# A change to a kernel

A Trainium2 kernel in raw Bass for eight cores. Each change is traced through the code before it is run; then its result is given, and at the end why.

## The inputs

From the reference program:

~~~python
D_MODEL = 1024
BATCH = 4
SEQ = 4096
DEPTH = 1
CHUNK = 64
Q_BLOCK = 128
N_HEADS = 8
HEAD_DIM = 64
V_DIM = 2 * HEAD_DIM
QK_WIDTH = N_HEADS * 2 * HEAD_DIM
ATTN_WIDTH = N_HEADS * V_DIM
CONV_CH = D_MODEL
CONV_WIDTH = 31
D_FF = 4 * D_MODEL
ROPE_THETA = 10000.0
LN_EPS = 1e-5
DEEPNORM_ALPHA = (2.0 * DEPTH) ** 0.25
DEEPNORM_BETA = (8.0 * DEPTH) ** -0.25
SPLIT_SIZES = (QK_WIDTH, QK_WIDTH, ATTN_WIDTH, 2 * CONV_CH, 2 * D_MODEL)
SPLIT_POINTS = tuple(int(v) for v in np.cumsum(SPLIT_SIZES)[:-1])
def setup_inputs(seed: int = 0) -> dict:
    key = jax.random.key(seed)
    ks = jax.random.split(key, 32)
    L, D = DEPTH, D_MODEL
    f32 = jnp.float32
    def nrm(k, shape, scale):
        return jax.random.normal(k, shape, f32) * scale
    x = jax.random.normal(ks[0], (BATCH, SEQ, D), f32)
    offset = jax.random.randint(ks[1], (BATCH, 1), 0, 1024, dtype=jnp.int32)
    positions = (offset + jnp.arange(SEQ, dtype=jnp.int32)[None, :]).astype(jnp.int32)
    s_in = D ** -0.5
    w_q = nrm(ks[2], (L, D, QK_WIDTH), s_in)
    w_k = nrm(ks[3], (L, D, QK_WIDTH), s_in)
    w_v = nrm(ks[4], (L, D, ATTN_WIDTH), s_in * DEEPNORM_BETA)
    w_glu = nrm(ks[5], (L, D, 2 * CONV_CH), s_in)
    w_gate = nrm(ks[6], (L, D, 2 * D), s_in)
    w_in = jnp.concatenate([w_q, w_k, w_v, w_glu, w_gate], axis=-1)
    return {
        "x": x,
        "positions": positions,
        "w_in": w_in,
        "b_glu": nrm(ks[7], (L, 2 * CONV_CH), 0.02),
        "b_gate": nrm(ks[8], (L, 2 * D), 0.02),
        "lambda_q1": nrm(ks[9], (L, HEAD_DIM), 0.1),
        "lambda_k1": nrm(ks[10], (L, HEAD_DIM), 0.1),
        "lambda_q2": nrm(ks[11], (L, HEAD_DIM), 0.1),
        "lambda_k2": nrm(ks[12], (L, HEAD_DIM), 0.1),
        "subln_g": 1.0 + nrm(ks[13], (L, V_DIM), 0.02),
        "dw_kernel": nrm(ks[14], (L, CONV_WIDTH, CONV_CH), CONV_WIDTH ** -0.5),
        "dw_bias": nrm(ks[15], (L, CONV_CH), 0.02),
        "conv_ln_g": 1.0 + nrm(ks[16], (L, CONV_CH), 0.02),
        "conv_ln_b": nrm(ks[17], (L, CONV_CH), 0.02),
        "w_pw2": nrm(ks[18], (L, CONV_CH, D), CONV_CH ** -0.5 * DEEPNORM_BETA),
        "b_pw2": nrm(ks[19], (L, D), 0.02),
        "w_out": nrm(ks[20], (L, D, D), D ** -0.5 * DEEPNORM_BETA),
        "ln1_g": 1.0 + nrm(ks[21], (L, D), 0.02),
        "ln1_b": nrm(ks[22], (L, D), 0.02),
        "w_ff1": nrm(ks[23], (L, D, D_FF), D ** -0.5),
        "w_ff2": nrm(ks[24], (L, D_FF, D), D_FF ** -0.5 * DEEPNORM_BETA),
        "ln2_g": 1.0 + nrm(ks[25], (L, D), 0.02),
        "ln2_b": nrm(ks[26], (L, D), 0.02),
    }
~~~

## The kernel

This version passes the check below. Parts that the changes do not touch are left out, as marked.

~~~python
import math
import numpy as np
from contextlib import ExitStack
import concourse.bass as bass
import concourse.mybir as mybir
from concourse.bass_utils import run_bass_kernel_spmd
F32 = mybir.dt.float32
BF16 = mybir.dt.bfloat16
I32 = mybir.dt.int32
AF = mybir.ActivationFunctionType
ALU = mybir.AluOpType
AX = mybir.AxisListType
D = 1024
KC = 8
SEQ = 4096
NB = 32
NO = 16
H = 8
TOK = 2048
LN_EPS = 1e-5
ALPHA = 2.0 ** 0.25
LAM_INIT = 0.8 - 0.6 * math.exp(0.0)
NPV = 312
NPR = 4480
PI = math.pi
NRB = 4
class Chain:
    def __init__(self, eng, sem):
        self.eng, self.sem, self.n = eng, sem, 0
    def mark(self, ins):
        ins.then_inc(self.sem, 1)
        self.n += 1
    def hold(self):
        self.eng.wait_ge(self.sem, self.n)
class Batch:
    def __init__(self, h, j, kind, slots, first, last, n, n_kind):
        self.h, self.j, self.kind, self.slots = h, j, kind, slots
        self.first, self.last = first, last
        self.n, self.n_kind = n, n_kind
        self.buf = n % 2
        self.jj = h * NO + j
def make_batches():
    heads, n, n_reg, n_own = [], 0, 0, 0
    for h in range(H):
        out = []
        for j in range(NO):
            cuts = [("r", list(range(s, min(s + 4, 2 * j)))) for s in range(0, 2 * j, 4)] + [("s", [2 * j, 2 * j + 1])]
            for i, (kind, slots) in enumerate(cuts):
                out.append(Batch(h, j, kind, slots, i == 0, i == len(cuts) - 1, n, n_reg if kind == "r" else n_own))
                n += 1
                if kind == "r":
                    n_reg += 1
                else:
                    n_own += 1
        heads.append(out)
    return heads
def attention_order(heads):
    order, pending = [], []
    def finish(keep):
        while len(pending) > keep:
            order.append(("finish",) + pending.pop(0))
    def proj(h, tb):
        order.append(("proj", h, tb))
        pending.append((h, tb))
    for tb in range(NB):
        proj(0, tb)
        finish(3)
    finish(0)
    for h in range(H):
        order.append(("load_qkv", h + 2))
        bs = heads[h]
        order.append(("qk", bs[0]))
        for i, b in enumerate(bs):
            order.append(("exp", b))
            if i + 1 < len(bs):
                order.append(("qk", bs[i + 1]))
            order.append(("pv", b))
            if b.first and h > 0:
                order.append(("att_t", h - 1, b.j))
            if b.first and h + 1 < H:
                finish(2)
                proj(h + 1, 2 * b.j)
            if b.last:
                order.append(("norm", b))
                if h + 1 < H:
                    finish(2)
                    proj(h + 1, 2 * b.j + 1)
        finish(0)
        if h > 0:
            order.append(("gates", h - 1))
        order.append(("head_end", h))
    for j in range(NO):
        order.append(("att_t", H - 1, j))
    order.append(("gates", H - 1))
    return order
class Prog:
    pass
def declare(nc, es):
    k = Prog()
    k.nc = nc
    dt = nc.dram_tensor
    k.xT = dt("xT", [D, SEQ], F32, kind="ExternalInput").ap()
    k.xhT = dt("xhT", [D, 512], F32, kind="ExternalInput").ap()
    k.xown = dt("xown", [TOK, D], F32, kind="ExternalInput").ap()
    k.pos_tm = dt("pos_tm", [128, NB], I32, kind="ExternalInput").ap()
    k.pos_blk = dt("pos_blk", [1, NB], I32, kind="ExternalInput").ap()
    k.w_in = dt("w_in", [D, 7168], F32, kind="ExternalInput").ap()
    k.w_pw2 = dt("w_pw2", [D, D], F32, kind="ExternalInput").ap()
    k.w_out = dt("w_out", [D, D], F32, kind="ExternalInput").ap()
    k.w_ff1 = dt("w_ff1", [D, 4096], F32, kind="ExternalInput").ap()
    k.w_ff2 = dt("w_ff2", [4096, D], F32, kind="ExternalInput").ap()
    k.pvec = dt("pvec", [128, NPV], F32, kind="ExternalInput").ap()
    k.prow = dt("prow", [1, NPR], F32, kind="ExternalInput").ap()
    k.ident_in = dt("ident", [128, 128], F32, kind="ExternalInput").ap()
    k.y = dt("y", [TOK, D], F32, kind="ExternalOutput").ap()
    def put(stack, name, shape, dtype):
        return stack.enter_context(nc.sbuf_tensor(name, shape, dtype))
    def pair(stack, name, shape, dtype, n=2):
        return [put(stack, "%s%d" % (name, i), shape, dtype) for i in range(n)]
    k.P8 = es.enter_context(nc.psum_tensor("P8", [128, 8, 512], F32))
    k.misc = k.P8[:, 7, :].bitcast(BF16)
    k.cm = put(es, "cm", [128, KC, TOK], BF16)
    k.pv = put(es, "pv", [128, NPV], F32)
    k.ident_f = put(es, "ident_f", [128, 128], F32)
    k.ident_b = put(es, "ident_b", [128, 128], BF16)
    k.ones_b = put(es, "ones_b", [128, 128], BF16)
    k.cst = put(es, "cst", [128, 8], F32)
    k.posi = put(es, "posi", [128, NB], I32)
    k.posbi = put(es, "posbi", [128, NB], I32)
    k.posf = put(es, "posf", [128, NB], F32)
    k.posbf = put(es, "posbf", [128, NB], F32)
    k.invf = put(es, "invf", [128, 32], F32)
    k.mb = put(es, "mb", [128, NO], F32)
    k.hv = put(es, "hv", [128, NO], F32)
    k.lamc = put(es, "lamc", [128, 8], F32)
    k.sg08 = put(es, "sg08", [128, 128], F32)
    ex = ExitStack()
    k.xT_bf = put(ex, "xT_bf", [128, KC, SEQ], BF16)
    k.cosT = put(ex, "cosT", [128, NB, 32], F32)
    k.sinT = put(ex, "sinT", [128, NB, 32], F32)
    k.xblk = [k.xT_bf[:, kk, :].rearrange("p (b t) -> p b t", t=128) for kk in range(KC)]
    eb = ExitStack()
    k.xh_bf = put(eb, "xh_bf", [128, KC, 512], BF16)
    eb1 = ExitStack()
    k.wgl = put(eb1, "wgl", [128, KC, 2048], BF16)
    k.diag = pair(eb1, "diag", [128, 31, 128], BF16)
    k.ubuf = pair(eb1, "ubuf", [128, NO, 160], BF16)
    k.sgb = pair(eb1, "sgb", [128, 512], F32)
    e0 = ExitStack()
    k.pr0 = put(e0, "pr0", [128, 384], F32)
    k.ang = put(e0, "ang", [128, NB, 32], F32)
    k.ang2 = put(e0, "ang2", [128, NB, 32], F32)
    k.angn = put(e0, "angn", [128, NB, 32], F32)
    k.angi = put(e0, "angi", [128, NB, 32], I32)
    k.lq = put(e0, "lq", [128, 128], F32)
    e0.close()
    eb1.close()
    eb2 = ExitStack()
    k.wpw = put(eb2, "wpw", [128, KC, D], BF16)
    k.ysq = pair(eb2, "ysq", [128, 512], BF16)
    k.mean = pair(eb2, "mean", [128, 512], F32)
    k.msq = pair(eb2, "msq", [128, 512], F32)
    k.rstd = pair(eb2, "rstd", [128, 512], F32)
    k.t1 = pair(eb2, "t1_", [128, 512], F32)
    k.zT = pair(eb2, "zT", [128, KC, 512], BF16)
    eb2.close()
    eb.close()
    ea = ExitStack()
    k.wqkv = pair(ea, "wqkv", [128, KC, 384], BF16)
    k.wg = put(ea, "wg", [128, KC, 256], BF16)
    k.KT = pair(ea, "KT", [128, SEQ], BF16)
    k.QT = pair(ea, "QT", [128, TOK], BF16)
    k.VX = pair(ea, "VX", [128, NB, 129], BF16)
    k.attT = put(ea, "attT", [128, TOK], BF16)
    k.PT = pair(ea, "PT", [128, 2, 512], BF16, 3)
    k.PTd = pair(ea, "PTd", [128, 2, 256], BF16)
    k.ra = pair(ea, "ra", [128, 256], F32, NRB)
    k.rb = pair(ea, "rb", [128, 256], F32, NRB)
    k.qk_tm = pair(ea, "qk_tm", [128, 256], BF16, NRB)
    k.Oc = pair(ea, "Oc", [128, 2, 132], F32)
    k.nst = pair(ea, "nst", [128, 8], F32)
    k.dd = pair(ea, "dd", [128, 128], F32)
    k.A16 = put(ea, "A16", [128, NO, 128], F32)
    k.ss16 = put(ea, "ss16", [128, 3, NO], F32)
    k.junk = put(ea, "junk", [128, 128], F32)
    k.att16 = put(ea, "att16", [128, NO, 128], BF16)
    k.sA = put(ea, "sA", [128, 512], F32)
    k.sC = put(ea, "sC", [128, 512], F32)
    ea.close()
    ex.close()
    et = ExitStack()
    k.pr = put(et, "pr", [128, 4096], F32)
    k.Wout = put(et, "Wout", [128, KC, D], BF16)
    k.W1 = pair(et, "W1_", [128, KC, 512], BF16)
    k.W2 = pair(et, "W2_", [128, 8, 512], BF16)
    k.xo = pair(et, "xo", [128, D], F32)
    k.r2 = put(et, "r2", [128, 4, D], F32)
    k.h1 = pair(et, "h1_", [128, 4, D], F32)
    k.h1b = put(et, "h1b", [128, D], BF16)
    k.h1T = put(et, "h1T", [128, KC, 512], BF16)
    k.hr = pair(et, "hr", [128, 512], F32)
    k.hidT = put(et, "hidT", [128, 32, 512], BF16)
    k.bst = pair(et, "bst", [128, 2, 6], F32)
    k.bmv = pair(et, "bmv", [128, 4], F32)
    et.close()
    k.s = {name: nc.alloc_semaphore(name) for name in (
        "d_init d_x d_xh d_wgl0 d_wgl1 d_wgl2 d_wgl3 d_wpw d_wqkv0 d_wqkv1 d_wg d_pr d_wout d_w10 d_w11 "
        "d_w20 d_w21 d_xo0 d_xo1 d_y0 d_y1 d_y2 d_y3 "
        "s_cst s_ang s_trig s_lam s_lexp s_consts "
        "s_glu s_sig s_u s_diag s_conv s_cm1 "
        "s_ysq s_stat s_norm s_sqrt s_t1 s_z s_pw2 s_cm2 "
        "s_ones s_proj s_rope s_qk s_miscq s_miscv s_score s_exp s_pv s_oc s_nrm s_hsq s_att16 "
        "s_gate s_sgA s_sgC s_merge "
        "s_mix s_res1 s_var s_std s_ln1 s_h1b s_tr s_h1T s_ff1 s_relu s_hid s_ff2 s_res2 s_ln2 "
        "s_dve").split()}
    return k
def own_tokens(k, kk, tg):
    return k.xblk[kk][:, 8 * tg + 1:8 * tg + 8:2, :]
def blocked(ap):
    return ap.rearrange("p (b t) -> p b t", t=128)
def misc_index(order):
    place = {}
    for item in order:
        if item[0] in ("finish", "att_t"):
            place[item] = len(place)
    return place
def program_sp(k):
    sp, s = k.nc.sync, k.s
    sp.dma_start(out=k.pv[:, :], in_=k.pvec[:, :]).then_inc(s["d_init"], 16)
    sp.dma_start(out=k.pr0[:, 0:128], in_=k.prow[0:1, 0:128].broadcast_to([128, 128])).then_inc(s["d_init"], 16)
    sp.dma_start(out=k.pr0[:, 128:384], in_=k.prow[0:1, 4224:4480].broadcast_to([128, 256])).then_inc(s["d_init"], 16)
    sp.dma_start(out=k.posi[:, :], in_=k.pos_tm[:, :]).then_inc(s["d_init"], 16)
    sp.dma_start(out=k.posbi[:, :], in_=k.pos_blk[0:1, :].broadcast_to([128, NB])).then_inc(s["d_init"], 16)
    sp.dma_start(out=k.ident_f[:, :], in_=k.ident_in[:, :]).then_inc(s["d_init"], 16)
    sp.wait_ge(s["s_merge"], 4 * H)
    sp.dma_start(out=k.pr[:, :], in_=k.prow[0:1, 128:4224].broadcast_to([128, 4096])).then_inc(s["d_pr"], 16)
    for tg in range(4):
        for tbl in range(4):
            tb = 4 * tg + tbl
            xs = tbl % 2
            if tb >= 2:
                sp.wait_ge(s["s_res1"], 2 * (tb - 1))
            sp.dma_start(out=k.xo[xs][:, :], in_=k.xown[tb * 128:(tb + 1) * 128, :]).then_inc(s["d_xo%d" % xs], 16)
        if tg > 0:
            store(k, tg - 1)
    store(k, 3)
    for tbl in range(4):
        sp.wait_ge(s["d_y%d" % tbl], 64)
def store(k, tg):
    sp, s = k.nc.sync, k.s
    for tbl in range(4):
        tb = 4 * tg + tbl
        sp.wait_ge(s["s_ln2"], tb + 1)
        sp.dma_start(out=k.y[tb * 128:(tb + 1) * 128, :], in_=k.r2[:, tbl, :]).then_inc(s["d_y%d" % tbl], 16)
def load_wgl(k, g4):
    k.nc.gpsimd.dma_start(
        out=k.wgl[:, :, g4 * 512:(g4 + 1) * 512],
        in_=k.w_in[:, 3072 + g4 * 512:3072 + (g4 + 1) * 512].rearrange("(k p) n -> p k n", p=128),
    ).then_inc(k.s["d_wgl%d" % g4], 16)
def load_wqkv(k, h):
    hb = h % 2
    for i, base in enumerate((0, 1024, 2048)):
        k.nc.gpsimd.dma_start(
            out=k.wqkv[hb][:, :, i * 128:(i + 1) * 128],
            in_=k.w_in[:, base + h * 128:base + (h + 1) * 128].rearrange("(k p) n -> p k n", p=128),
        ).then_inc(k.s["d_wqkv%d" % hb], 16)
def load_wg(k, h):
    for i, base in enumerate((5120, 6144)):
        k.nc.gpsimd.dma_start(
            out=k.wg[:, :, i * 128:(i + 1) * 128],
            in_=k.w_in[:, base + h * 128:base + (h + 1) * 128].rearrange("(k p) n -> p k n", p=128),
        ).then_inc(k.s["d_wg"], 16)
def load_w1(k, q):
    g, i = q % 8, q % 2
    k.nc.gpsimd.dma_start(
        out=k.W1[i][:, :, :], in_=k.w_ff1[:, g * 512:(g + 1) * 512].rearrange("(k p) n -> p k n", p=128),
    ).then_inc(k.s["d_w1%d" % i], 16)
def load_w2(k, q):
    hf, g8, i = (q % 8) // 4, q % 4, q % 2
    k.nc.gpsimd.dma_start(
        out=k.W2[i][:, :, :],
        in_=k.w_ff2[g8 * 1024:(g8 + 1) * 1024, hf * 512:(hf + 1) * 512].rearrange("(fl p) n -> p fl n", p=128),
    ).then_inc(k.s["d_w2%d" % i], 16)
def program_pool(k, order):
    po, s = k.nc.gpsimd, k.s
    po.dma_start(out=k.xh_bf[:, :, :], in_=k.xhT.rearrange("(k p) n -> p k n", p=128)).then_inc(s["d_xh"], 16)
    load_wgl(k, 0)
    load_wgl(k, 2)
    for kk in range(KC):
        for hf in range(2):
            po.dma_start(out=k.xT_bf[:, kk, hf * 2048:(hf + 1) * 2048],
                         in_=k.xT[kk * 128:(kk + 1) * 128, hf * 2048:(hf + 1) * 2048]).then_inc(s["d_x"], 16)
    load_wgl(k, 1)
    load_wgl(k, 3)
# ... lines 295 to 302 left out
    for hf in range(2):
        po.dma_start(out=k.wpw[:, :, hf * 512:(hf + 1) * 512],
                     in_=k.w_pw2[:, hf * 512:(hf + 1) * 512].rearrange("(k p) n -> p k n", p=128)
                     ).then_inc(s["d_wpw"], 16)
    po.wait_ge(s["s_cm1"], 32)
    for tg in range(4):
# ... lines 309 to 321 left out
    for item in order:
        if item[0] == "proj":
# ... lines 324 to 326 left out
            RA = k.ra[p % NRB][:, :].rearrange("p (c t d) -> p c t d", c=4, t=2)
            RB = k.rb[p % NRB][:, :].rearrange("p (c t d) -> p c t d", c=4, t=2)
            QK = k.qk_tm[p % NRB][:, :].rearrange("p (c t d) -> p c t d", c=4, t=2)
            po.wait_ge(s["s_rope"], p + 1)
            if p >= NRB:
                po.wait_ge(s["s_miscq"], k.fin_pe[p - NRB] + 1)
            po.tensor_tensor(out=QK[:, cs, 0, :], in0=RA[:, cs, 0, :], in1=RB[:, cs, 1, :], op=ALU.subtract)
            po.tensor_tensor(out=QK[:, cs, 1, :], in0=RB[:, cs, 0, :], in1=RA[:, cs, 1, :],
                             op=ALU.add).then_inc(s["s_qk"], 1)
        elif item[0] == "load_qkv" and item[1] < H:
            po.wait_ge(s["s_proj"], NB * (item[1] - 1))
            load_wqkv(k, item[1])
        elif item[0] == "gates" and item[1] + 1 < H:
            po.wait_ge(s["s_gate"], 8 * (item[1] + 1))
            load_wg(k, item[1] + 1)
    po.wait_ge(s["s_merge"], 4 * H)
    for hf in range(2):
        po.dma_start(out=k.Wout[:, :, hf * 512:(hf + 1) * 512],
                     in_=k.w_out[:, hf * 512:(hf + 1) * 512].rearrange("(k p) n -> p k n", p=128)
                     ).then_inc(s["d_wout"], 16)
    load_w1(k, 0)
    load_w1(k, 1)
    load_w2(k, 0)
    load_w2(k, 1)
    for tg in range(4):
# ... lines 352 to 361 left out
def program_pe(k, order):
    pe, s, P8 = k.nc.tensor, k.s, k.P8
    pe.wait_ge(s["d_xh"], 16)
    for c in range(KC):
        if c == 0:
            pe.wait_ge(s["d_wgl0"], 16)
            pe.wait_ge(s["d_wgl2"], 16)
        if c == 4:
            pe.wait_ge(s["d_wgl1"], 16)
            pe.wait_ge(s["d_wgl3"], 16)
        for grp in range(5):
            g = c * 5 + grp
            if g == 1:
                pe.wait_ge(s["d_x"], 256)
            if g >= 2:
                pe.wait_ge(s["s_u"], g - 1)
# ... lines 378 to 388 left out
        for tg in range(4):
# ... lines 390 to 395 left out
                               k.ubuf[c % 2][:, 4 * tg:4 * tg + 4, 2 + t:2 + t + 128], start=(t == 0), stop=(t == 30))
            mm.then_inc(s["s_conv"], 1)
    pe.wait_ge(s["s_cm1"], 32)
    def stats(tg):
        if tg >= 1:
            pe.wait_ge(s["s_norm"], tg)
        for c in range(KC):
            i = tg * KC + c
            pe.matmul(P8[:, 6, :], k.ones_b[:, :], k.cm[:, c, tg * 512:(tg + 1) * 512], start=(c == 0), stop=(c == KC - 1))
            pe.wait_ge(s["s_ysq"], i + 1)
            pe.matmul(P8[:, 7, :], k.ones_b[:, :], k.ysq[c % 2][:, :], start=(c == 0),
                      stop=(c == KC - 1)).then_inc(s["s_stat"], 1)
    stats(0)
    stats(1)
    for tg in range(4):
        if tg + 2 < 4:
            stats(tg + 2)
        if tg == 0:
            pe.wait_ge(s["d_wpw"], 32)
        pe.wait_ge(s["s_z"], 8 * tg + 8)
        for dc in range(KC):
            o = tg * KC + dc
            if o >= 2:
                pe.wait_ge(s["s_cm2"], o - 1)
            for c in range(KC):
                mm = pe.matmul(P8[:, o % 2, :], k.wpw[:, c, dc * 128:(dc + 1) * 128], k.zT[tg % 2][:, c, :],
                               start=(c == 0), stop=(c == KC - 1))
            mm.then_inc(s["s_pw2"], 1)
    place = misc_index(order)
    for i in range(2):
        pe.wait_ge(s["s_cm2"], 32)
    gated = 0
    for item in order:
        if item[0] == "proj":
            _, h, tb = item
            p = h * NB + tb
            c0 = 0 if tb % 2 else 128
            if tb == 0:
                pe.wait_ge(s["d_wqkv%d" % (h % 2)], 48 * (h // 2 + 1))
            if p >= 1:
                pe.wait_ge(s["s_rope"], p)
            for kk in range(KC):
                mm = pe.matmul(P8[:, 6, c0:384], k.xT_bf[:, kk, tb * 128:(tb + 1) * 128], k.wqkv[h % 2][:, kk, c0:384],
                               start=(kk == 0), stop=(kk == KC - 1))
            mm.then_inc(s["s_proj"], 1)
        elif item[0] == "finish":
            _, h, tb = item
            p = h * NB + tb
            pe.wait_ge(s["s_qk"], p + 1)
            if place[item] >= 1:
                pe.wait_ge(s["s_miscv"], place[item])
            mm = pe.transpose(k.misc[:, 0:128], k.qk_tm[p % NRB][:, 128:256], k.ident_b[:, :])
            if tb % 2:
                mm = pe.transpose(k.misc[:, 128:256], k.qk_tm[p % NRB][:, 0:128], k.ident_b[:, :])
            mm.then_inc(s["s_miscq"], 1)
        elif item[0] == "att_t":
            _, h, j = item
            pe.wait_ge(s["s_att16"], h * NO + j + 1)
            pe.wait_ge(s["s_miscv"], place[item])
            pe.transpose(k.misc[:, 256:384], k.att16[:, j, :], k.ident_b[:, :]).then_inc(s["s_miscq"], 1)
        elif item[0] == "qk":
            b = item[1]
            pe.wait_ge(s["s_miscv"], place[("finish", b.h, max(2 * b.j + 1, b.slots[-1]))] + 1)
            if b.n >= 2:
                pe.wait_ge(s["s_exp"], b.n - 1)
            if gated:
                pe.wait_ge(s["s_sgC"], 4 * gated)
            for c in range(2):
                for i, sl in enumerate(b.slots):
                    mm = pe.matmul(P8[:, 2 * b.buf + c, i * 128:(i + 1) * 128],
                                   k.KT[b.h % 2][64 * c:64 * c + 64, sl * 128:(sl + 1) * 128],
                                   k.QT[b.h % 2][64 * c:64 * c + 64, b.j * 128:(b.j + 1) * 128], start=True, stop=True)
            mm.then_inc(s["s_score"], 1)
        elif item[0] == "pv":
            b = item[1]
            pt = k.PT[b.n_kind % 3] if b.kind == "r" else k.PTd[b.n_kind % 2]
            pe.wait_ge(s["s_exp"], b.n + 1)
            if b.first and b.jj >= 2:
                pe.wait_ge(s["s_oc"], b.jj - 1)
            if b.n == 0:
                pe.wait_ge(s["s_ones"], 2)
            for c in range(2):
                for i, sl in enumerate(b.slots):
                    mm = pe.matmul(P8[:, 4 + b.jj % 2, c * 129:(c + 1) * 129], pt[:, c, i * 128:(i + 1) * 128],
                                   k.VX[b.h % 2][:, sl, 0:129], start=(b.first and c == 0 and i == 0), stop=False,
                                   skip_group_check=True)
            mm.then_inc(s["s_pv"], 1)
        elif item[0] == "gates":
            h = item[1]
            pe.wait_ge(s["d_wg"], 32 * (h + 1))
            pe.wait_ge(s["s_exp"], k.n_batches_to[min(h + 2, H)])
            for tg in range(4):
                if tg >= 2:
                    pe.wait_ge(s["s_sgC"], 4 * h + tg - 1)
                for half in range(2):
                    bank = P8[:, 2 * (tg % 2) + half, :]
                    for kk in range(KC):
                        mm = pe.matmul(blocked(bank), k.wg[:, kk, half * 128:(half + 1) * 128], own_tokens(k, kk, tg),
                                       start=(kk == 0), stop=(kk == KC - 1))
                    mm.then_inc(s["s_gate"], 1)
            gated = h + 1
    pe.wait_ge(s["d_wout"], 32)
    def mix(tg):
        for tbl in range(4):
            tb = 4 * tg + tbl
            for hf in range(2):
                i = 2 * tb + hf
                bank = P8[:, 4 + i % 4, :]
                if tg == 0:
                    pe.wait_ge(s["s_merge"], 4 * H)
                if i >= 4:
                    pe.wait_ge(s["s_res1"], i - 3)
                if tbl < 2 and tg >= 1:
                    pe.wait_ge(s["s_relu"], 32 * tg)
                    pe.wait_ge(s["s_h1T"], 4 * tg)
                for c in range(KC):
                    mm = pe.matmul(bank, k.cm[:, c, tb * 128:(tb + 1) * 128], k.Wout[:, c, hf * 512:(hf + 1) * 512],
                                   start=(c == 0), stop=(c == KC - 1))
                mm.then_inc(s["s_mix"], 1)
    def turn(tg):
        for tbl in range(4):
            tb = 4 * tg + tbl
            bank = P8[:, 6 + tbl % 2, :].bitcast(BF16)
            pe.wait_ge(s["s_h1b"], tb + 1)
            pe.wait_ge(s["s_res1"], 8 * tg + 8)
            if tbl >= 2:
                pe.wait_ge(s["s_h1T"], tb - 1)
            for c in range(KC):
                mm = pe.transpose(bank[:, c * 128:(c + 1) * 128], k.h1b[:, c * 128:(c + 1) * 128], k.ident_b[:, :])
            mm.then_inc(s["s_tr"], 1)
    def ff1(tg):
        pe.wait_ge(s["s_h1T"], 4 * tg + 4)
        pe.wait_ge(s["s_res1"], 8 * tg + 8)
        for f in range(32):
            n, q = tg * 32 + f, tg * 8 + f // 4
            if f % 4 == 0:
                pe.wait_ge(s["d_w1%d" % (q % 2)], 16 * (q // 2 + 1))
            if n >= 2:
                pe.wait_ge(s["s_relu"], n - 1)
            for c in range(KC):
                mm = pe.matmul(P8[:, 4 + f % 2, :], k.W1[q % 2][:, c, (f % 4) * 128:(f % 4 + 1) * 128], k.h1T[:, c, :],
                               start=(c == 0), stop=(c == KC - 1))
            mm.then_inc(s["s_ff1"], 1)
    def ff2(tg, hf):
        for g8 in range(4):
            q = tg * 8 + hf * 4 + g8
            pe.wait_ge(s["d_w2%d" % (q % 2)], 16 * (q // 2 + 1))
            pe.wait_ge(s["s_hid"], 32 * tg + 8 * g8 + 8)
            if g8 == 0 and q >= 8:
                pe.wait_ge(s["s_res2"], 4 * (q // 4))
            if g8 == 0 and q == 4:
                pe.wait_ge(s["s_res2"], 4)
            for tbl in range(4):
                for fl in range(8):
                    mm = pe.matmul(P8[:, tbl, :], k.hidT[:, 8 * g8 + fl, tbl * 128:(tbl + 1) * 128], k.W2[q % 2][:, fl, :],
                                   start=(g8 == 0 and fl == 0), stop=(g8 == 3 and fl == 7))
            mm.then_inc(s["s_ff2"], 1)
    mix(0)
    turn(0)
    for tg in range(4):
# ... lines 556 to 562 left out
def program_act(k, order):
    ac, s, P8, cst, pv = k.nc.scalar, k.s, k.P8, k.cst, k.pv
# ... lines 565 to 570 left out
    ac.activation(out=k.lamc[:, 2:4], in_=k.lamc[:, 0:2], func=AF.Exp, bias=cst[:, 0:1],
                  scale=1.0).then_inc(s["s_lexp"], 1)
    ac.wait_ge(s["d_init"], 96)
    ac.wait_ge(s["s_consts"], 1)
    for c in range(KC):
# ... lines 576 to 582 left out
        for tg in range(4):
# ... lines 584 to 587 left out
    def norm(tg):
        ac.wait_ge(s["s_norm"], tg + 1)
        ac.activation(out=k.msq[tg % 2][:, :], in_=k.msq[tg % 2][:, :], func=AF.Sqrt, bias=cst[:, 2:3],
                      scale=1.0).then_inc(s["s_sqrt"], 1)
        if tg >= 2:
            ac.wait_ge(s["s_pw2"], 8 * (tg - 1))
        for c in range(KC):
            i = tg * KC + c
            ac.wait_ge(s["s_t1"], i + 1)
            ac.activation(out=k.zT[tg % 2][:, c, :], in_=k.t1[c % 2][:, :], func=AF.Silu, bias=pv[:, 48 + c:49 + c],
                          scale=pv[:, 40 + c:41 + c]).then_inc(s["s_z"], 1)
    norm(0)
    for tg in range(4):
# ... lines 601 to 608 left out
    for item in order:
        if item[0] == "exp":
# ... lines 611 to 619 left out
            else:
# ... lines 621 to 628 left out
                ac.activation(out=pt[64:128, :, 192:256], in_=st[64:128, :, 192:256], func=AF.Exp,
                              bias=cst[64:128, 0:1], scale=0.125).then_inc(s["s_exp"], 1)
        elif item[0] == "norm":
            b = item[1]
            ac.wait_ge(s["s_pv"], b.n + 1)
            if b.jj >= 2:
                ac.wait_ge(s["s_nrm"], b.jj - 1)
            ac.copy(out=k.Oc[b.jj % 2][:, :, 0:129],
                    in_=P8[:, 4 + b.jj % 2, 0:258].rearrange("p (c v) -> p c v", c=2)).then_inc(s["s_oc"], 1)
        elif item[0] == "gates":
            h = item[1]
            for tg in range(4):
                ac.wait_ge(s["s_gate"], 8 * h + 2 * tg + 1)
                if h + tg:
                    ac.wait_ge(s["s_merge"], 4 * h + tg)
                ac.activation(out=k.sA[:, :], in_=P8[:, 2 * (tg % 2), :], func=AF.Sigmoid, bias=pv[:, 16 + h:17 + h],
                              scale=1.0).then_inc(s["s_sgA"], 1)
                ac.wait_ge(s["s_gate"], 8 * h + 2 * tg + 2)
                ac.activation(out=k.sC[:, :], in_=P8[:, 2 * (tg % 2) + 1, :], func=AF.Sigmoid, bias=pv[:, 24 + h:25 + h],
                              scale=1.0).then_inc(s["s_sgC"], 1)
        elif item[0] == "head_end":
            h = item[1]
            ac.wait_ge(s["s_nrm"], NO * (h + 1))
            ac.activation(out=k.ss16[:, 1, :], in_=k.ss16[:, 0, :], func=AF.Sqrt, bias=cst[:, 2:3],
                          scale=1.0 / 128.0).then_inc(s["s_hsq"], 1)
    ac.wait_ge(s["s_merge"], 4 * H)
    def std(n):
        ac.wait_ge(s["s_var"], n + 1)
        ac.activation(out=k.bmv[n % 2][:, 2:3], in_=k.bmv[n % 2][:, 1:2], func=AF.Sqrt, bias=cst[:, 2:3],
                      scale=1.0).then_inc(s["s_std"], 1)
    def turn(tg):
        for tbl in range(4):
            tb = 4 * tg + tbl
            ac.wait_ge(s["s_ln1"], tb + 1)
            if tb >= 1:
                ac.wait_ge(s["s_tr"], tb)
            ac.copy(out=k.h1b[:, :], in_=k.h1[tg % 2][:, tbl, :]).then_inc(s["s_h1b"], 1)
            ac.wait_ge(s["s_tr"], tb + 1)
            if tg >= 1 and tbl == 0:
                ac.wait_ge(s["s_ff1"], 32 * tg)
            ac.copy(out=k.h1T[:, :, tbl * 128:(tbl + 1) * 128],
                    in_=P8[:, 6 + tbl % 2, :].bitcast(BF16).rearrange("p (c t) -> p c t", t=128)).then_inc(s["s_h1T"], 1)
# ... lines 671 to 673 left out
    for tg in range(4):
# ... lines 675 to 687 left out
def program_dve(k, order):
    ve, s, P8, pv = k.nc.vector, k.s, k.P8, k.pv
    own = Chain(ve, s["s_dve"])
    ve.wait_ge(s["s_cst"], 1)
    ve.wait_ge(s["d_init"], 96)
    ve.tensor_copy(out=k.ident_b[:, :], in_=k.ident_f[:, :])
    ve.tensor_copy(out=k.posf[:, :], in_=k.posi[:, :])
    own.mark(ve.tensor_copy(out=k.posbf[:, :], in_=k.posbi[:, :]))
# ... lines 696 to 698 left out
    own.mark(ve.tensor_tensor(out=k.ang[:, :, :], in0=k.posf[:, :].unsqueeze(2).broadcast_to([128, NB, 32]),
                              in1=k.invf[:, :].unsqueeze(1).to_broadcast([128, NB, 32]), op=ALU.mult))
# ... lines 701 to 704 left out
        own.mark(ve.tensor_scalar(out=k.angi[:, :, :], in0=k.ang[:, :, :], scalar1=1.0 / (2 * PI), scalar2=None, op0=ALU.mult))
        own.hold()
        own.mark(ve.tensor_copy(out=k.angn[:, :, :], in_=k.angi[:, :, :]))
# ... lines 708 to 710 left out
        own.mark(ve.scalar_tensor_tensor(out=k.ang2[:, :, :], in0=k.angn[:, :, :], scalar=-c1, in1=k.ang[:, :, :],
                                         op0=ALU.mult, op1=ALU.add))
        own.hold()
        own.mark(ve.scalar_tensor_tensor(out=k.ang2[:, :, :], in0=k.angn[:, :, :], scalar=-c2, in1=k.ang2[:, :, :],
                                         op0=ALU.mult, op1=ALU.add))
        own.hold()
        ve.tensor_scalar(out=k.ang2[:, :, :], in0=k.ang2[:, :, :], scalar1=-3.141592, scalar2=3.141592,
                         op0=ALU.max, op1=ALU.min).then_inc(s["s_ang"], 1)
    ve.tensor_tensor(out=k.lq[:, 0:64], in0=k.pr0[:, 128:192], in1=k.pr0[:, 192:256], op=ALU.mult)
    own.mark(ve.tensor_tensor(out=k.lq[:, 64:128], in0=k.pr0[:, 256:320], in1=k.pr0[:, 320:384], op=ALU.mult))
    own.hold()
    ve.reduce_sum(out=k.lamc[:, 0:1], in_=k.lq[:, 0:64], axis=AX.X)
    ve.reduce_sum(out=k.lamc[:, 1:2], in_=k.lq[:, 64:128], axis=AX.X).then_inc(s["s_lam"], 1)
    ve.wait_ge(s["s_lexp"], 1)
    own.mark(ve.tensor_tensor(out=k.lamc[:, 4:5], in0=k.lamc[:, 2:3], in1=k.lamc[:, 3:4], op=ALU.subtract))
    own.hold()
    ve.tensor_scalar(out=k.lamc[:, 5:6], in0=k.lamc[:, 4:5], scalar1=-1.0, scalar2=-LAM_INIT, op0=ALU.mult, op1=ALU.add)
    ve.tensor_scalar(out=k.sg08[:, :], in0=k.pr0[:, 0:128], scalar1=1.0 - LAM_INIT, scalar2=None, op0=ALU.mult)
    pb2 = k.posbf[:, :].rearrange("p (j t) -> p j t", t=2)
    own.mark(ve.tensor_tensor(out=k.mb[:, :], in0=pb2[:, :, 0], in1=pb2[:, :, 1], op=ALU.is_gt))
    own.hold()
    ve.tensor_scalar(out=k.mb[:, :], in0=k.mb[:, :], scalar1=-30000.0, scalar2=None, op0=ALU.mult)
    own.mark(ve.tensor_reduce(out=k.lamc[:, 6:7], in_=k.posbf[:, :], axis=AX.X, op=ALU.min))
    own.hold()
    ve.tensor_scalar(out=k.hv[:, :], in0=pb2[:, :, 1], scalar1=k.lamc[:, 6:7], scalar2=None,
                     op0=ALU.is_gt).then_inc(s["s_consts"], 1)
    ve.wait_ge(s["s_consts"], 1)
    ve.wait_ge(s["s_trig"], 2)
    for c in range(KC):
# ... lines 740 to 746 left out
        for grp in range(5):
# ... lines 748 to 750 left out
            if grp == 0:
# ... lines 752 to 755 left out
                ve.tensor_tensor(out=ub[:, :, 0:32], in0=ub[:, :, 0:32],
                                 in1=k.hv[:, :].unsqueeze(2).broadcast_to([128, NO, 32]), op=ALU.mult)
            else:
                tg = grp - 1
                ve.scalar_tensor_tensor(out=ub[:, 4 * tg:4 * tg + 4, 32:160], in0=blocked(ga), scalar=pv[:, c:c + 1],
                                        in1=blocked(sg), op0=ALU.add, op1=ALU.mult).then_inc(s["s_u"], 1)
    def norm_a(tg):
        i = tg % 2
        ve.wait_ge(s["s_stat"], 8 * tg + 8)
        own.mark(ve.tensor_copy(out=k.mean[i][:, :], in_=P8[:, 6, :]))
        own.hold()
        own.mark(ve.tensor_tensor(out=k.msq[i][:, :], in0=P8[:, 6, :], in1=k.mean[i][:, :], op=ALU.mult))
        own.hold()
        ve.tensor_tensor(out=k.msq[i][:, :], in0=P8[:, 7, :], in1=k.msq[i][:, :], op=ALU.subtract).then_inc(s["s_norm"], 1)
    def norm_b(tg):
        i = tg % 2
        ve.wait_ge(s["s_sqrt"], tg + 1)
        own.mark(ve.reciprocal(out=k.rstd[i][:, :], in_=k.msq[i][:, :]))
        own.hold()
        for c in range(KC):
            n = tg * KC + c
            tt = k.t1[c % 2]
            if n >= 2:
                ve.wait_ge(s["s_z"], n - 1)
            own.mark(ve.tensor_tensor(out=tt[:, :], in0=k.cm[:, c, tg * 512:(tg + 1) * 512], in1=k.mean[i][:, :],
                                      op=ALU.subtract))
            own.hold()
            ve.tensor_tensor(out=tt[:, :], in0=tt[:, :], in1=k.rstd[i][:, :], op=ALU.mult).then_inc(s["s_t1"], 1)
    norm_a(0)
    norm_b(0)
    norm_a(1)
    for tg in range(4):
        if tg + 1 < 4:
            norm_b(tg + 1)
        if tg + 2 < 4:
            norm_a(tg + 2)
    place = misc_index(order)
    for item in order:
        if item[0] == "proj":
            _, h, tb = item
            p = h * NB + tb
            c0 = 0 if tb % 2 else 128
            nco = 4 if tb % 2 else 2
            cs = slice(4 - nco, 4)
            pps = P8[:, 6, :]
            T = pps[:, c0:256].rearrange("p (c t d) -> p c t d", c=nco, t=2)
            cosb = k.cosT[:, tb, :].unsqueeze(1).unsqueeze(1).to_broadcast([128, nco, 2, 32])
            sinb = k.sinT[:, tb, :].unsqueeze(1).unsqueeze(1).to_broadcast([128, nco, 2, 32])
            RA = k.ra[p % NRB][:, :].rearrange("p (c t d) -> p c t d", c=4, t=2)
            RB = k.rb[p % NRB][:, :].rearrange("p (c t d) -> p c t d", c=4, t=2)
            ve.wait_ge(s["s_proj"], p + 1)
            ve.tensor_copy(out=k.VX[h % 2][:, tb, 0:128], in_=pps[:, 256:384])
            if p >= NRB:
                ve.wait_ge(s["s_qk"], p - NRB + 1)
            ve.tensor_tensor(out=RA[:, cs], in0=T, in1=cosb, op=ALU.mult)
            ve.tensor_tensor(out=RB[:, cs], in0=T, in1=sinb, op=ALU.mult).then_inc(s["s_rope"], 1)
        elif item[0] == "finish":
            _, h, tb = item
            ve.wait_ge(s["s_miscq"], place[item] + 1)
            mm = ve.tensor_copy(out=k.KT[h % 2][:, tb * 128:(tb + 1) * 128], in_=k.misc[:, 0:128])
            if tb % 2:
                mm = ve.tensor_copy(out=k.QT[h % 2][:, (tb // 2) * 128:(tb // 2 + 1) * 128], in_=k.misc[:, 128:256])
            mm.then_inc(s["s_miscv"], 1)
        elif item[0] == "att_t":
            _, h, j = item
            ve.wait_ge(s["s_miscq"], place[item] + 1)
            ve.tensor_copy(out=k.attT[:, j * 128:(j + 1) * 128], in_=k.misc[:, 256:384]).then_inc(s["s_miscv"], 1)
        elif item[0] == "norm":
            b = item[1]
            oc, st, d = k.Oc[b.jj % 2], k.nst[b.jj % 2], k.dd[b.jj % 2]
            ve.wait_ge(s["s_oc"], b.jj + 1)
            own.mark(ve.reciprocal(out=st[:, 0:2], in_=oc[:, :, 128]))
            own.hold()
            own.mark(ve.tensor_tensor(out=st[:, 2:3], in0=st[:, 1:2], in1=k.lamc[:, 5:6], op=ALU.mult))
            own.hold()
            own.mark(ve.tensor_scalar(out=d[:, :], in0=oc[:, 0, 0:128], scalar1=st[:, 0:1], scalar2=None, op0=ALU.mult))
            own.hold()
            own.mark(ve.scalar_tensor_tensor(out=k.A16[:, b.j, :], in0=oc[:, 1, 0:128], scalar=st[:, 2:3], in1=d[:, :],
                                             op0=ALU.mult, op1=ALU.add))
            own.hold()
            ve.scalar_tensor_tensor(out=k.junk[:, :], in0=k.A16[:, b.j, :], scalar=1.0, in1=k.A16[:, b.j, :],
                                    op0=ALU.mult, op1=ALU.mult, accum_out=k.ss16[:, 0, b.j:b.j + 1]).then_inc(s["s_nrm"], 1)
        elif item[0] == "head_end":
            h = item[1]
            ve.wait_ge(s["s_hsq"], h + 1)
            own.mark(ve.reciprocal(out=k.ss16[:, 2, :], in_=k.ss16[:, 1, :]))
            own.hold()
            if h >= 1:
                ve.wait_ge(s["s_miscq"], place[("att_t", h - 1, NO - 1)] + 1)
            for j in range(NO):
                ve.scalar_tensor_tensor(out=k.att16[:, j, :], in0=k.A16[:, j, :], scalar=k.ss16[:, 2, j:j + 1],
                                        in1=k.sg08[:, :], op0=ALU.mult, op1=ALU.mult).then_inc(s["s_att16"], 1)
        elif item[0] == "gates":
            h = item[1]
            ve.wait_ge(s["s_miscv"], place[("att_t", h, NO - 1)] + 1)
            for tg in range(4):
                sl = slice(tg * 512, (tg + 1) * 512)
                ve.wait_ge(s["s_sgA"], 4 * h + tg + 1)
                ve.tensor_tensor(out=k.sA[:, :], in0=k.sA[:, :], in1=k.attT[:, sl], op=ALU.mult)
                ve.wait_ge(s["s_sgC"], 4 * h + tg + 1)
                own.mark(ve.tensor_tensor(out=k.sC[:, :], in0=k.sC[:, :], in1=k.cm[:, h, sl], op=ALU.mult))
                own.hold()
                ve.tensor_tensor(out=k.cm[:, h, sl], in0=k.sA[:, :], in1=k.sC[:, :], op=ALU.add).then_inc(s["s_merge"], 1)
    ve.wait_ge(s["s_merge"], 4 * H)
    ve.wait_ge(s["d_pr"], 16)
    def layer_norm(n, row, g, b, done):
        st, mv = k.bst[n % 2], k.bmv[n % 2]
        ve.bn_stats(out=st[:, 0, :], in_=row[:, 0:512])
        own.mark(ve.bn_stats(out=st[:, 1, :], in_=row[:, 512:1024]))
        own.hold()
        ve.bn_aggr(out=mv[:, 0:2], in_=st[:, :, :].rearrange("p a b -> p (a b)")).then_inc(s["s_var"], 1)
        ve.wait_ge(s["s_std"], n + 1)
        own.mark(ve.reciprocal(out=mv[:, 3:4], in_=mv[:, 2:3]))
        own.hold()
        own.mark(ve.tensor_scalar(out=row, in0=row, scalar1=mv[:, 0:1], scalar2=mv[:, 3:4], op0=ALU.subtract, op1=ALU.mult))
        own.hold()
        own.mark(ve.tensor_tensor(out=row, in0=row, in1=g, op=ALU.mult))
        own.hold()
        ve.tensor_tensor(out=row, in0=row, in1=b, op=ALU.add).then_inc(done, 1)
    def res1(tg):
        for tbl in range(4):
            tb = 4 * tg + tbl
            ve.wait_ge(s["d_xo%d" % (tbl % 2)], 16 * (tb // 2 + 1))
            for hf in range(2):
                hs = slice(hf * 512, (hf + 1) * 512)
                ve.wait_ge(s["s_mix"], 2 * tb + hf + 1)
                ve.scalar_tensor_tensor(out=k.h1[tg % 2][:, tbl, hs], in0=k.xo[tbl % 2][:, hs], scalar=ALPHA,
                                        in1=P8[:, 4 + (2 * tb + hf) % 4, :], op0=ALU.mult,
                                        op1=ALU.add).then_inc(s["s_res1"], 1)
    def ln1(tg):
        for tbl in range(4):
            tb = 4 * tg + tbl
            ve.wait_ge(s["s_res1"], 2 * tb + 2)
            layer_norm(tbl if tg == 0 else 4 + 8 * (tg - 1) + tbl, k.h1[tg % 2][:, tbl, :], k.pr[:, 0:1024],
                       k.pr[:, 1024:2048], s["s_ln1"])
    def res2(tg, hf):
        hs = slice(hf * 512, (hf + 1) * 512)
        ve.wait_ge(s["s_ff2"], 8 * tg + 4 * hf + 4)
        for tbl in range(4):
            if tg >= 1 and hf == 0:
                ve.wait_ge(s["d_y%d" % tbl], 16 * tg)
            ve.scalar_tensor_tensor(out=k.r2[:, tbl, hs], in0=k.h1[tg % 2][:, tbl, hs], scalar=ALPHA, in1=P8[:, tbl, :],
                                    op0=ALU.mult, op1=ALU.add).then_inc(s["s_res2"], 1)
    res1(0)
    ln1(0)
    for tg in range(4):
        for f in range(32):
            ve.wait_ge(s["s_relu"], tg * 32 + f + 1)
            if f == 0 and tg >= 1:
                ve.wait_ge(s["s_ff2"], 8 * tg)
            ve.tensor_tensor(out=k.hidT[:, f, :], in0=k.hr[f % 2][:, :], in1=k.hr[f % 2][:, :],
# ... lines 907 to 916 left out
def build_program():
# ... lines 918 to 921 left out
    order = attention_order(heads)
# ... lines 923 to 925 left out
    k.n_batches_to = [sum(len(bs) for bs in heads[:h]) for h in range(H + 1)]
    place = misc_index(order)
    k.fin_pe = [place[("finish", p // NB, p % NB)] for p in range(H * NB)]
    program_sp(k)
    program_pool(k, order)
# ... lines 931 to 934 left out
def ctx_order(half):
    if half == 1:
        return list(range(NB))
    o = []
    for i in range(0, NB, 2):
        o += [i + 1, i]
    return o
def make_in_maps(inp):
# ... lines 943 to 960 left out
    for core in range(8):
        b, half = core // 2, core % 2
        order = ctx_order(half)
        tok_idx = np.concatenate([np.arange(g * 128, (g + 1) * 128) for g in order])
        xb = x[b]
        xT = np.ascontiguousarray(xb[tok_idx].T)
        own_blocks = [2 * j + half for j in range(NO)]
        own_idx = np.concatenate([np.arange(g * 128, (g + 1) * 128) for g in own_blocks])
        xown = np.ascontiguousarray(xb[own_idx])
        xh = np.zeros((NO * 32, D), dtype=np.float32)
        for j, g in enumerate(own_blocks):
            if g > 0:
# ... lines 973 to 976 left out
        pos_blk = np.ascontiguousarray(pos_ctx.reshape(NB, 128)[:, 0].reshape(1, NB)).astype(np.int32)
        maps.append(dict(xT=xT, xhT=xhT, xown=xown, pos_tm=pos_tm, pos_blk=pos_blk, w_in=w_in, w_pw2=w_pw2,
                         w_out=w_out, w_ff1=w_ff1, w_ff2=w_ff2, pvec=pvec, prow=prow, ident=ident))
    return maps
def kernel(**inputs):
    maps = make_in_maps(inputs)
    nc = build_program()
    res = run_bass_kernel_spmd(nc, maps, core_ids=list(range(8)))
    out = np.zeros((4, SEQ, D), dtype=np.float32)
    for core in range(8):
        b, half = core // 2, core % 2
        yc = np.asarray(res.results[core]["y"], dtype=np.float32)
        for j in range(NO):
            g = 2 * j + half
            out[b, g * 128:(g + 1) * 128] = yc[j * 128:(j + 1) * 128]
    return out
~~~

## The check

Each version is built for the chip and then run in the instruction-level simulator with its race detector on. The run must end, and the outputs must be finite and agree with the reference within bounds. A version can fail by a data race, a semaphore race, a deadlock, NaN or inf, wrong values, a read of memory that it has not written, or a refusal by the build. The simulator fills memory that was never written with NaN and refuses most reads of bytes that still belong to an earlier tile.

## Change 1, to the kernel above

~~~diff
--- before.py
+++ after.py
@@ -75,8 +75,6 @@
             if i + 1 < len(bs):
                 order.append(("qk", bs[i + 1]))
             order.append(("pv", b))
-            if b.first and h > 0:
-                order.append(("att_t", h - 1, b.j))
             if b.first and h + 1 < H:
                 finish(2)
                 proj(h + 1, 2 * b.j)
@@ -89,8 +87,6 @@
         if h > 0:
             order.append(("gates", h - 1))
         order.append(("head_end", h))
-    for j in range(NO):
-        order.append(("att_t", H - 1, j))
     order.append(("gates", H - 1))
     return order
 class Prog:
@@ -204,7 +200,7 @@
     k.bmv = pair(et, "bmv", [128, 4], F32)
     et.close()
     k.s = {name: nc.alloc_semaphore(name) for name in (
-        "d_init d_x d_xh d_wgl0 d_wgl1 d_wgl2 d_wgl3 d_wpw d_wqkv0 d_wqkv1 d_wg d_pr d_wout d_w10 d_w11 "
+        "d_init d_x d_xh d_wgl0 d_wgl1 d_wgl2 d_wgl3 d_wpw d_wqkv0 d_wqkv1 d_wg d_att d_pr d_wout d_w10 d_w11 "
         "d_w20 d_w21 d_xo0 d_xo1 d_y0 d_y1 d_y2 d_y3 "
         "s_cst s_ang s_trig s_lam s_lexp s_consts "
         "s_glu s_sig s_u s_diag s_conv s_cm1 "
@@ -221,7 +217,7 @@
 def misc_index(order):
     place = {}
     for item in order:
-        if item[0] in ("finish", "att_t"):
+        if item[0] == "finish":
             place[item] = len(place)
     return place
 def program_sp(k):
@@ -232,6 +228,12 @@
     sp.dma_start(out=k.posi[:, :], in_=k.pos_tm[:, :]).then_inc(s["d_init"], 16)
     sp.dma_start(out=k.posbi[:, :], in_=k.pos_blk[0:1, :].broadcast_to([128, NB])).then_inc(s["d_init"], 16)
     sp.dma_start(out=k.ident_f[:, :], in_=k.ident_in[:, :]).then_inc(s["d_init"], 16)
+    for h in range(H):
+        sp.wait_ge(s["s_att16"], NO * (h + 1))
+        if h:
+            sp.wait_ge(s["s_merge"], 4 * h)
+        sp.dma_start_transpose(out=k.attT[:, :].rearrange("p (j t) -> p j t", t=128),
+                               in_=k.att16[:, :, :].rearrange("p j d -> p (j d)")).then_inc(s["d_att"], 16)
     sp.wait_ge(s["s_merge"], 4 * H)
     sp.dma_start(out=k.pr[:, :], in_=k.prow[0:1, 128:4224].broadcast_to([128, 4096])).then_inc(s["d_pr"], 16)
     for tg in range(4):
@@ -448,11 +450,6 @@
             if tb % 2:
                 mm = pe.transpose(k.misc[:, 128:256], k.qk_tm[p % NRB][:, 0:128], k.ident_b[:, :])
             mm.then_inc(s["s_miscq"], 1)
-        elif item[0] == "att_t":
-            _, h, j = item
-            pe.wait_ge(s["s_att16"], h * NO + j + 1)
-            pe.wait_ge(s["s_miscv"], place[item])
-            pe.transpose(k.misc[:, 256:384], k.att16[:, j, :], k.ident_b[:, :]).then_inc(s["s_miscq"], 1)
         elif item[0] == "qk":
             b = item[1]
             pe.wait_ge(s["s_miscv"], place[("finish", b.h, max(2 * b.j + 1, b.slots[-1]))] + 1)
@@ -485,7 +482,7 @@
             pe.wait_ge(s["d_wg"], 32 * (h + 1))
             pe.wait_ge(s["s_exp"], k.n_batches_to[min(h + 2, H)])
             for tg in range(4):
-                if tg >= 2:
+                if h or tg >= 2:
                     pe.wait_ge(s["s_sgC"], 4 * h + tg - 1)
                 for half in range(2):
                     bank = P8[:, 2 * (tg % 2) + half, :]
@@ -816,10 +813,6 @@
             if tb % 2:
                 mm = ve.tensor_copy(out=k.QT[h % 2][:, (tb // 2) * 128:(tb // 2 + 1) * 128], in_=k.misc[:, 128:256])
             mm.then_inc(s["s_miscv"], 1)
-        elif item[0] == "att_t":
-            _, h, j = item
-            ve.wait_ge(s["s_miscq"], place[item] + 1)
-            ve.tensor_copy(out=k.attT[:, j * 128:(j + 1) * 128], in_=k.misc[:, 256:384]).then_inc(s["s_miscv"], 1)
         elif item[0] == "norm":
             b = item[1]
             oc, st, d = k.Oc[b.jj % 2], k.nst[b.jj % 2], k.dd[b.jj % 2]
@@ -841,13 +834,13 @@
             own.mark(ve.reciprocal(out=k.ss16[:, 2, :], in_=k.ss16[:, 1, :]))
             own.hold()
             if h >= 1:
-                ve.wait_ge(s["s_miscq"], place[("att_t", h - 1, NO - 1)] + 1)
+                ve.wait_ge(s["d_att"], 16 * h)
             for j in range(NO):
                 ve.scalar_tensor_tensor(out=k.att16[:, j, :], in0=k.A16[:, j, :], scalar=k.ss16[:, 2, j:j + 1],
                                         in1=k.sg08[:, :], op0=ALU.mult, op1=ALU.mult).then_inc(s["s_att16"], 1)
         elif item[0] == "gates":
             h = item[1]
-            ve.wait_ge(s["s_miscv"], place[("att_t", h, NO - 1)] + 1)
+            ve.wait_ge(s["d_att"], 16 * (h + 1))
             for tg in range(4):
                 sl = slice(tg * 512, (tg + 1) * 512)
                 ve.wait_ge(s["s_sgA"], 4 * h + tg + 1)
~~~

### Trace

1. The diff, hunk by hunk.
 - `attention_order`: both `att_t` emissions go; `finish`, `proj`, `gates` and `head_end` keep their order.
 - `declare`: new semaphore `d_att`.
 - `misc_index`: counts `finish` items only.
 - `program_sp`: eight `dma_start_transpose` from `att16` to `attT`, +16 on `d_att`, after waits on `s_att16` and `s_merge`.
 - `program_pe`: the `att_t` branch (bank 7, columns 256:384) goes; the `gates` wait on `s_sgC` becomes `if h or tg >= 2`.
 - `program_dve`: the `att_t` copy goes; `head_end` and `gates` wait on `d_att`.
 Parts of `build_program`, `program_act` and `program_pool` are left out and not changed.

2. Counts on bank 7. `s_miscq` and `s_miscv` are now raised only by `finish` on PE and DVE. Items come out in p order, so `place[("finish", h, tb)]` = 32h + tb and runs from 0 to 255. PE p=0 has no wait; p=1 waits `s_miscv` >= 1; p=255 waits >= 255, so each transpose follows the DVE copy of the previous one. DVE waits `place + 1`. Pool's `k.fin_pe[p - NRB] + 1` at p=4 is 1, at p=255 is 252: the transposes that last read that `qk_tm` buffer. `fin_pe` is rebuilt from the same `place`, so no stale index remains. The `qk` wait for head 0, j=0 is `place[(finish,0,1)] + 1` = 2, and for head 7's last batch 256. All are reachable, and bank 7 stays exclusive.

3. Is `att16` complete when the DMA reads it? DVE `head_end` raises `s_att16` 16 times, once per `j`. SP waits 16 for h=0, 64 for h=3, 128 for h=7, exactly the totals after each head. The writes and the counts come from one engine, and the final increment belongs to the last write. All 16 slots of 128 columns are therefore filled, with no NaN left over in the source.

4. Can `att16` be overwritten under the DMA? `head_end` h waits `d_att` >= 16h when h >= 1: for h=1 that is 16, which is the DMA of head 0; for h=7 it is 112, the DMA of head 6. The Trainium skill's DMA page says that only the full 16 means the data has landed. Two DMAs in flight on one semaphore would spoil that, so: can DMA h and h-1 overlap? DMA h needs `s_att16` = 16(h+1), produced after DVE saw `d_att` >= 16h. They cannot overlap, and each wait is met by one set of increments only.

5. Can `attT` be overwritten while DVE reads it? DMA h waits `s_merge` >= 4h. `gates` h-1 reads `attT` in `in1=k.attT[:, sl]` and then raises `s_merge` on a later DVE instruction, for 4 groups, so 4h means those reads are over. h=0 has no earlier reader. As `attT` lies on storage used in the conv phases, its first write needs those phases finished: the DMA of head 0 follows `s_att16` = 16, which follows the norms, the head 0 matmuls and the `s_cm2` >= 32 wait on PE. Covered.

6. Is `attT` written before it is read? DVE `gates` h waits `d_att` >= 16(h+1): 16 for h=0, 128 for h=7. That is the DMA of the same head, and nothing later can have begun.

7. Do the new waits form a cycle? Head 0: `head_end` 0 raises 16, DMA 0 runs, `gates` 0 sits at the end of head 1. At the end of head h the DVE order is `gates` h-1 (needs DMA h-1, which needs `head_end` h-1 and `s_merge` 4(h-1)), then `head_end` h. The last trip is `gates` 6, `head_end` 7, DMA 7 (needs `s_merge` 28 from `gates` 6), `gates` 7. SP does nothing else in that stretch: its initial loads stand in front and the `pr` and `xo` loads wait `s_merge` 32 anyway. No cycle.

8. PE lost a wait on `s_att16`. In the tail that wait stood between `gates` 6 and `gates` 7, and so kept gate banks 0 to 3 from being rewritten under ACT. The new condition covers it: for h=7, tg=0 waits `s_sgC` >= 27, which is `gates` 6 with tg=2 on banks 0 and 1; tg=1 waits 28, tg=3 on banks 2 and 3; tg=2 waits 29 and tg=3 waits 30. `sgA` precedes `sgC` on ACT, a strict FIFO. For h=1, tg=0 waits 3, met during head 1. In the middle heads `qk` also waits `4 * gated`.

9. Other things that used the removed items as order: `KT`, `QT` and `VX` rewrites follow `s_miscq` and `s_proj`, which PE raises after the previous user's matmuls. `mix` takes banks 4 to 7 after `s_merge` >= 32; DVE's last reads of banks 6 and 7 precede those merges in its queue, and the Oc copies from 4 and 5 feed them. Pool's `wg` reload waits `s_gate` 8(h+1), unchanged.

10. Is the new operand legal? The Trainium skill's DMA page asks for HWDGE, an SBUF destination, a 2-byte type, a partition count that is a multiple of 16 and 32-byte alignment. SP issues it, both tiles are BF16, 128 partitions, whole tiles of 4096 bytes per partition. That page also warns that two transposing streams corrupt each other; the printed lines have one stream, on SP, one transfer at a time. The printed Pool transfers beside it are ordinary loads, and there are no remote writes. Descriptors remain bounded by a 512 KiB transfer.

11. Are the values in the right place? The source is `[t, (j d)]`, 128 by 2048; its transpose has row j*128+d. The destination view `p j t` has `attT[d, j*128+t]` in place (d, j, t). With the rows split in blocks of 128 this is what the PE transposes produced. How the builder folds 2048 rows into a three-dimensional output is not stated in the Trainium skill, so a residual risk of refusal or another folding stays here.

12. Weighing: no race, wait cycle or unwritten read was found. The riskiest new access is the DMA write of `attT` beside DVE's gate reads, closed by `sp.wait_ge(s["s_merge"], 4 * h)` and `ve.wait_ge(s["d_att"], 16 * (h + 1))`. The forecast is a pass, with the folding of the transposed output as the main doubt.

Verdict before the run: it passes the check (chance of passing: 80 in 100).

### Result

The version passed the check. It also gave the right result on a Trainium2 chip.

## Why change 1 passed

A near version failed with a data race:

~~~text
PsumBankConflict: PSUM bank conflict (core 0): PE WRITE(P8) and the earlier Activation READ(P8) both use PSUM bank 0, partitions 0-31, and nothing orders them: the earlier instruction is Activation instruction #1227 and engine PE is only synchronized with Activation instructions through #1226.
Prior Instruction I-24361 : ACT Activation out=[dt.float32@sA_set:[[512, 128], [1, 512]]] in=[dt.float32@P8_set:[[4096, 128], [1, 512]], dt.float32@pv_set+22:[[312, 128], [1, 1]], 1, 0] func=ActivationFunctionType.Sigmoid  update:S[s_sgA]++1
[cut]
~~~

From that version to this one:

~~~diff
--- before.py
+++ after.py
@@ -483,5 +483,5 @@
             pe.wait_ge(s["s_exp"], k.n_batches_to[min(h + 2, H)])
             for tg in range(4):
-                if tg >= 2:
+                if h or tg >= 2:
                     pe.wait_ge(s["s_sgC"], 4 * h + tg - 1)
                 for half in range(2):
~~~

The weakest place is the tail, where `gates` 6 is followed by `gates` 7 with no `qk` between. In the kernel above, PE reached `gates` 7 through the `att_t` items, whose `s_att16` wait came from DVE `head_end`, behind `s_hsq` and so behind ACT's sigmoids of `gates` 6. Change 1 removes that chain. What is left in front of PE's first tg=0 matmul is `d_wg`, `s_exp`, and from `gates` 6 tg=3 an `s_sgC` of 26, which covers the sigmoids of `gates` 6 only through tg=1. Pool's `d_wg` load waits on `s_gate`, which PE raises.

The near version, with `if tg >= 2:`, shows the gap. The message has PE writing bank 0 while an Activation Sigmoid reads it into `sA`; its bias `pv_set+22` is column 16+h with h=6, so the read is of head 6. The message prints no tg, but bank 0 serves only tg=0 and tg=2, and the wait for 26 covers tg=0, so the read is that of tg=2. PE is synchronized through #1226 and the read is #1227, which agrees: the tg=2 `sA` sigmoid is the next ACT instruction after the tg=1 `sC` sigmoid that raises 26.

`if h or tg >= 2:` makes h=7, tg=0 wait for 27, the tg=2 sigmoids of head 6, and tg=1 wait for 28. The rule is that two engines on one bank and quadrant need an ordering: the message reports a breach of it, and the Trainium skill's PSUM page says the hardware raises an error there. The run on the chip gave the right result.

The trace in hindsight. The forecast was right. Step 8 decided it: it saw that the removed `s_att16` wait stood between `gates` 6 and `gates` 7, and recounted 27, 28, 29 and 30 for the new one. Steps 3 to 6 closed the `att16` and `attT` reuse with `s_att16`, with `s_merge` at 4h and with 16, 112 and 128 on `d_att`, and step 7 ruled out a wait cycle. Step 12 ranked the `attT` write as riskiest, while the near version broke at the gate banks of step 8. Step 11 left open how 2048 transposed rows fold into the `p j t` output; the pass and the chip run settle that for this shape. Step 10 relied on printed Pool transfers only.

To carry over. When a change removes an instruction with its waits, list which other buffers those waits kept apart, here PSUM gate banks that the removed transposes never touched, and recount the guard at the place where two users become neighbours, such as the last pair of a loop.
